# A change to a kernel

A Trainium2 kernel in Tile for eight cores. Each change is traced through the code before it is run; then its result is given, and at the end why.

## The inputs

From the reference program:

~~~python
D_MODEL = 1024
BATCH = 1
SEQ = 512
DEPTH = 1
D_MIX = D_MODEL
HEAD_DIM = 64
RWKV_HEADS = 6
D_RWKV = RWKV_HEADS * HEAD_DIM
DECAY_LORA = 64
AAA_LORA = 64
GATE_LORA = 128
RWKV_LNX_EPS = 64e-5
MOBA_HEADS = 6
D_MOBA = MOBA_HEADS * HEAD_DIM
MOBA_BLOCK = 256
MOBA_TOPK = 3
MOBA_QCHUNK = 32
GMLP_GROUPS = 4
D_GMLP = GMLP_GROUPS * HEAD_DIM
GMLP_CHUNK = 128
D_FF = ((8 * D_MODEL // 3 + 255) // 256) * 256
NORM_EPS = 1e-6
A_COLS = 3 * D_RWKV + DECAY_LORA + AAA_LORA + GATE_LORA
B_COLS = 3 * D_MOBA
C_COLS = 2 * D_GMLP
D_IN = A_COLS + B_COLS + C_COLS
kernel_name = "hymba_rwkv7_moba_gmlp_block"
_first_inputs = setup_float32
_narrow_inputs = setup_float32
~~~

The reference program's inputs, by name, type and shape, before any split over the cores:

~~~text
x: bfloat16 [1, 512, 1024]
pre_mix_g: bfloat16 [1, 1024]
w_in: bfloat16 [1, 1024, 3072]
rwkv_mu: bfloat16 [1, 1408]
rwkv_w0: bfloat16 [1, 384]
rwkv_w2: bfloat16 [1, 64, 384]
rwkv_a0: bfloat16 [1, 384]
rwkv_a2: bfloat16 [1, 64, 384]
rwkv_g2: bfloat16 [1, 128, 384]
rwkv_k_k: bfloat16 [1, 384]
rwkv_k_a: bfloat16 [1, 384]
rwkv_r_k: bfloat16 [1, 6, 64]
rwkv_lnx_g: bfloat16 [1, 384]
rwkv_lnx_b: bfloat16 [1, 384]
gmlp_ln_g: bfloat16 [1, 256]
gmlp_ln_b: bfloat16 [1, 256]
gmlp_w_s: bfloat16 [1, 4, 128, 128]
gmlp_b_s: bfloat16 [1, 4, 128]
w_out: bfloat16 [1, 1024, 1024]
post_mix_g: bfloat16 [1, 1024]
pre_ffn_g: bfloat16 [1, 1024]
w_ffn_in: bfloat16 [1, 1024, 5632]
w_ffn_out: bfloat16 [1, 2816, 1024]
post_ffn_g: bfloat16 [1, 1024]
~~~

## The kernel

This version passes the check below. Parts that the changes do not touch are left out, as marked.

~~~python
import math
from contextlib import ExitStack
import concourse.bass as bass
from concourse import mybir
BF = mybir.dt.bfloat16
F32 = mybir.dt.float32
AF = mybir.ActivationFunctionType
OP = mybir.AluOpType
AX = mybir.AxisListType
ALL = [list(range(8))]
def input_shard_spec():
    return {"w_ffn_out": (None, ("core_a", "core_b", "hbm"), None)}
def kernel(tc, ins, outs):
    nc = tc.nc
    V, S, P, T = nc.vector, nc.scalar, nc.gpsimd, nc.tensor
    with (
        ExitStack() as stack,
        tc.sbuf_pool(name="sb", bufs=1) as sb,
        tc.psum_pool(name="pa", bufs=3) as pa,
        tc.psum_pool(name="pb", bufs=2) as pb,
        tc.psum_pool(name="pd", bufs=1) as pd,
        tc.psum_pool(name="pc", bufs=2) as pc,
    ):
        def bank(pool, shape=None, dt=F32):
            return pool.tile(shape or [128, 512], dt, name="bank")
        def tl(name, shape, dt=BF, tag=None):
            return sb.tile(shape, dt, name=name, tag=tag or name)
        x_in = ins["x"][0]
        w_in = ins["w_in"][0]
        xs = [tl(f"x{i}", [128, 1024]) for i in range(4)]
        gcol = tl("gcol8", [8, 128])
        nc.sync.dma_start(out=xs[0][:], in_=x_in[0:128, :])
        nc.scalar.dma_start(out=xs[1][:], in_=x_in[128:256, :])
        nc.sync.dma_start(out=xs[2][:], in_=x_in[256:384, :])
        nc.scalar.dma_start(out=gcol[:], in_=ins["pre_mix_g"].rearrange("l (k p) -> (l k) p", p=128))
        nc.sync.dma_start(out=xs[3][:], in_=x_in[384:512, :])
        ident = tl("ident", [128, 128])
        V.memset(ident[:], 1.0)
        P.affine_select(out=ident[:], in_=ident[:], pattern=[[-1, 128]], compare_op=OP.is_equal, fill=0.0, base=0, channel_multiplier=1)
        mhalf = tl("mhalf", [128, 4], F32)
        V.memset(mhalf[:], -0.5)
        gpat = tl("gpat", [128, 3], F32)
        V.memset(gpat[:], 0.5)
        V.memset(gpat[:, 1:2], 0.0)
        prm = tl("prm", [32, 128])
        V.memset(prm[:], 0.0)
        pidp = nc.gpsimd.partition_id()
        tri = tl("tri", [128, 2, 128])
        V.memset(tri[:], 1.0)
        low = tl("low", [128, 128])
        V.memset(low[:], 1.0)
        blk8 = tl("blk8", [128, 128])
        V.memset(blk8[:], 1.0)
        cbias = tl("cbias", [128, 128])
        V.memset(cbias[:], 0.0)
        hT = tl("hT", [128, 8, 513])
        V.memset(hT[:, :, 0:1], 0.0)
        ones2 = tl("ones2", [128, 2])
        V.memset(ones2[:], 0.0)
        V.memset(ones2[0:64, 0:1], 1.0)
        V.memset(ones2[64:128, 1:2], 1.0)
        ones64 = tl("ones64", [128, 64])
        V.memset(ones64[:], 1.0)
# ... lines 64 to 69 left out
        L = tl("L", [128, 4, 65], F32)
# ... lines 71 to 77 left out
        def prow(eng, row, ap):
            n = ap.shape[0]
            eng.dma_start(
                out=prm[row : row + n, :].rearrange("p (a c) -> p a c", a=2),
                in_=ap.unsqueeze(1).broadcast_to([n, 2, 64]),
            )
# ... lines 84 to 95 left out
        def wcols(name, segs):
            width = sum(n for _, n in segs)
            t = tl(name, [128, 8, width])
            o = 0
            for start, n in segs:
                nc.sync.dma_start(
                    out=t[:, :, o : o + n],
                    in_=w_in[:, bass.ds(start, n)].rearrange("(k p) c -> p k c", p=128),
                )
                o += n
            return t
        w_k = wcols("w_k", [(384 + hd, 64)])
        w_r = wcols("w_r", [(0 + hd, 64)])
        prow(nc.sync, 9, ins["rwkv_k_a"][:, hs])
        prow(nc.sync, 10, rk_flat[:, hs])
        w_v = wcols("w_v", [(768 + hd, 64), (1408 + 768 + hd, 64)])
        wa2 = tl("wa2", [128, 2, 64])
        for e in range(2):
            nc.sync.dma_start(out=wa2[64 * e : 64 * e + 64, 0, :], in_=ins["rwkv_w2"][0][:, hs])
        for e in range(2):
            nc.sync.dma_start(out=wa2[64 * e : 64 * e + 64, 1, :], in_=ins["rwkv_a2"][0][:, hs])
        w_q = wcols("w_q", [(1408 + hd, 64), (1408 + 384 + hd, 64)])
        nc.sync.dma_start(out=wl[:, :, 128:256], in_=w_in[:, 1280:1408].rearrange("(k p) c -> p k c", p=128))
        g2 = tl("g2", [128, 64])
        nc.sync.dma_start(out=g2[:], in_=ins["rwkv_g2"][0][:, hs])
        lng = tl("lng", [128, 2, 64])
        nc.sync.dma_start(out=lng[:, 0, :], in_=ins["rwkv_lnx_g"][:, hs].broadcast_to([128, 64]))
        nc.sync.dma_start(out=lng[:, 1, :], in_=ins["rwkv_lnx_b"][:, hs].broadcast_to([128, 64]))
        wg = tl("wg", [128, 8, 384])
        gm = nc.sync.snap((pid % 2) * 128)
        for o, start in enumerate([gm + 2560, gm + 2816, 2944 - gm]):
            nc.sync.dma_start(out=wg[:, :, 128 * o : 128 * o + 128], in_=w_in[:, bass.ds(start, 128)].rearrange("(k p) c -> p k c", p=128))
        def rsqrt(name, ss, scale, eps, n=1):
            t = tl(name, [128, n], F32)
            V.tensor_scalar(out=t[:], in0=ss, scalar1=scale, scalar2=eps, op0=OP.mult, op1=OP.add)
            r = tl(name + "r", [128, n], F32)
            P.tensor_tensor(out=r[:], in0=t[:], in1=mhalf[:, 0:n], op=OP.pow)
            return r
        gps = bank(pc, [128, 8], BF)
        T.transpose(gps[:], gcol[:], ident[0:8, 0:8])
        gpre = tl("gpre", [128, 8], F32)
        ssx = tl("ssx", [128, 4, 2], F32)
        sq = tl("sqs", [128, 1, 1024])
        rt = tl("rt", [128, 4], F32)
        ri = tl("ri", [128, 4], F32)
        hps = [[bank(pa), bank(pa), bank(pa), bank(pd)], None]
        def h_tile(i):
            if i == 2:
                hps[1] = [bank(pb), bank(pb), bank(pc), bank(pc)]
            dg = tl(f"dg{i}", [128, 128])
            V.tensor_scalar(out=dg[:], in0=ident[:], scalar1=ri[:, i : i + 1], scalar2=32.0, op0=OP.mult, op1=OP.mult)
            for k in range(8):
                o = 256 * (k % 2) + 128 * (i % 2)
                T.matmul(hps[i // 2][k // 2][:, o : o + 128], xs[i][:, 128 * k : 128 * k + 128], dg[:], start=True, stop=True)
        def h_evac(u):
            for j in range(4):
                src = hps[u][j][:].rearrange("p (k t) -> p k t", k=2)
                dst = hT[:, 2 * j : 2 * j + 2, 1 + 256 * u : 257 + 256 * u]
                if j % 2 == 0:
                    V.tensor_tensor(out=dst, in0=src, in1=gpre[:, 2 * j : 2 * j + 2].unsqueeze(2).broadcast_to([128, 2, 256]), op=OP.mult)
                else:
                    for k in range(2):
                        S.activation(out=dst[:, k], in_=src[:, k], func=AF.Copy, scale=gpre[:, 2 * j + k : 2 * j + k + 1])
        def square(i):
            S.activation(out=sq[:, 0, 0:400], in_=xs[i][:, 0:400], func=AF.Square, accum_out=ssx[:, i, 0:1])
            V.tensor_tensor_reduce(out=sq[:, 0, 400:1024], in0=xs[i][:, 400:1024], in1=xs[i][:, 400:1024], scale=1.0, scalar=0.0, op0=OP.mult, op1=OP.add, accum_out=ssx[:, i, 1:2])
        def rinv(i):
            V.tensor_scalar(out=rt[:, i : i + 1], in0=ssx[:, i, 0:1], scalar1=ssx[:, i, 1:2], scalar2=1024e-6, op0=OP.add, op1=OP.add)
            P.tensor_tensor(out=ri[:, i : i + 1], in0=rt[:, i : i + 1], in1=mhalf[:, 0:1], op=OP.pow)
        mgb = tl("mgb", [128, 2, 2, 64])
        mlow = tl("mlow", [128, 2, 64])
        m8 = tl("m8", [128, 64])
        mn8 = tl("mn8", [128, 64])
        i2 = tl("i2", [128, 64])
        with tc.manual_schedule(engines={mybir.EngineType.DVE, mybir.EngineType.Pool}):
            square(0)
            square(1)
            rinv(0)
            square(2)
            rinv(1)
            h_tile(0)
            square(3)
            rinv(2)
            h_tile(1)
            rinv(3)
# ... lines 181 to 184 left out
            h_evac(1)
            P.affine_select(out=tri[:, 0, :], in_=tri[:, 0, :], pattern=[[1, 128]], compare_op=OP.is_gt, fill=0.0, base=0, channel_multiplier=-1)
            P.affine_select(out=tri[:, 1, :], in_=tri[:, 1, :], pattern=[[1, 128]], compare_op=OP.is_ge, fill=0.0, base=0, channel_multiplier=-1)
            P.affine_select(out=low[:], in_=low[:], pattern=[[-1, 128]], compare_op=OP.is_gt, fill=0.0, base=0, channel_multiplier=1)
            b8v = blk8[:].rearrange("p (b j) -> p b j", j=8)
            P.affine_select(out=b8v, in_=b8v, pattern=[[-8, 16], [0, 8]], compare_op=OP.is_ge, fill=0.0, base=0, channel_multiplier=1)
            P.affine_select(out=b8v, in_=b8v, pattern=[[8, 16], [0, 8]], compare_op=OP.is_ge, fill=0.0, base=7, channel_multiplier=-1)
            P.affine_select(out=cbias[:], in_=cbias[:], pattern=[[-1, 128]], compare_op=OP.is_ge, fill=-1e30, base=0, channel_multiplier=1)
            for p in range(2):
                q = slice(64 * p, 64 * p + 64)
# ... lines 195 to 224 left out
        grow = tl("grow", [4, 3, 256])
        for j, nm in enumerate(["post_mix_g", "pre_ffn_g", "post_ffn_g"]):
            nc.sync.dma_start(out=grow[:, j, :], in_=ins[nm].rearrange("l (q c) -> (l q) c", q=4))
        wf = tl("wf", [128, 8, 2, 352])
# ... lines 229 to 235 left out
        nc.sync.dma_start(out=wd[0:96, 2, :], in_=ins["w_ffn_out"][0][256:352, :])
        pps = bank(pc, [128, 32], BF)
        T.transpose(pps[:], prm[:], ident[0:32, 0:32])
        pcol = tl("pcol", [128, 32], F32)
        V.tensor_copy(out=pcol[:], in_=pps[:])
        V.memset(pcol[64:128, 2:3], 0.0)
        omu = tl("omu", [128, 6], F32)
        V.tensor_scalar(out=omu[:], in0=pcol[:, 0:6], scalar1=-1.0, scalar2=1.0, op0=OP.mult, op1=OP.add)
        half = tl("half", [128, 2], F32)
        V.tensor_scalar(out=half[:], in0=pcol[:, 6:8], scalar1=0.5, scalar2=None, op0=OP.mult)
        hka = tl("hka", [128, 2], F32)
        V.tensor_scalar(out=hka[:, 0:1], in0=pcol[:, 9:10], scalar1=0.5, scalar2=None, op0=OP.mult)
        V.tensor_scalar(out=hka[:, 1:2], in0=pcol[:, 9:10], scalar1=-0.5, scalar2=1.0, op0=OP.mult, op1=OP.add)
        k_k = pcol[:, 8:9]
        r_k = pcol[:, 10:11]
        def split_proj(w, cs, row):
            ps = bank(pa)
            for k in range(8):
                for e in range(2):
                    T.matmul(ps[64 * e : 64 * e + 64, 0:257], w[:, k, cs], hT[:, k, 256 * e : 256 * e + 257], start=(k == 0), stop=(k == 7))
            return ps
        def split_shift(ps, row):
            t = tl(f"sp{row}", [128, 256])
            S.activation(out=t[:], in_=ps[:, 1:257], func=AF.Copy, scale=omu[:, row : row + 1])
            o = tl(f"so{row}", [128, 256])
            V.scalar_tensor_tensor(out=o[:], in0=ps[:, 0:256], scalar=pcol[:, row : row + 1], in1=t[:], op0=OP.mult, op1=OP.add)
            return o
        def full_proj(pool, w, cs):
            ps = bank(pool)
            for k in range(8):
                T.matmul(ps[:], w[:, k, cs], hT[:, k, 1:513], start=(k == 0), stop=(k == 7))
            return ps
        def full_shift(ps, row):
            t = tl(f"fp{row}", [128, 512])
            S.activation(out=t[:], in_=ps[:], func=AF.Copy, scale=omu[:, row : row + 1])
            V.scalar_tensor_tensor(out=t[:, 1:512], in0=ps[:, 0:511], scalar=pcol[:, row : row + 1], in1=t[:, 1:512], op0=OP.mult, op1=OP.add)
            return t
# ... lines 273 to 278 left out
        S.activation(out=thw[:], in_=wdx[:], func=AF.Tanh)
        kx = split_shift(kps, 1)
        sqk = tl("sqk", [128, 256])
        S.activation(out=sqk[:], in_=kx[:], func=AF.Square, scale=k_k)
        rps = split_proj(w_r, c64, 0)
        zps = bank(pc, [128, 256])
        for e in range(2):
            q = slice(64 * e, 64 * e + 64)
            T.matmul(zps[q, :], wa2[q, 0, :], thw[q, :], start=True, stop=True)
        adx = split_shift(adp, 4)
        nps = bank(pc, [128, 4])
        for f in range(2):
            T.matmul(nps[:, 2 * f : 2 * f + 2], sqk[:, 128 * f : 128 * f + 128], ones2[:], start=True, stop=True)
        nmx = tl("nmx", [128, 4], F32)
        V.tensor_scalar(out=nmx[:], in0=nps[:], scalar1=1e-24, scalar2=None, op0=OP.max)
        nri = tl("nri", [128, 4], F32)
        P.tensor_tensor(out=nri[:], in0=nmx[:], in1=mhalf[:], op=OP.pow)
        tz = tl("tz", [128, 256], F32)
        S.activation(out=tz[:], in_=zps[:], func=AF.Tanh, scale=0.5, bias=half[:, 0:1])
        hc = -0.5 * math.exp(-0.5)
        V.tensor_scalar(out=dz[:, :, 1:65], in0=tz[:].rearrange("p (c t) -> p c t", c=4), scalar1=hc, scalar2=hc, op0=OP.mult, op1=OP.add)
        V.tensor_tensor_scan(out=L[:].rearrange("p c t -> p (c t)"), data0=lmask[:].rearrange("p c t -> p (c t)"), data1=dz[:].rearrange("p c t -> p (c t)"), initial=0.0, op0=OP.mult, op1=OP.add)
        vps = full_proj(pa, w_v, slice(0, 128))
        rx = split_shift(rps, 0)
        aps = bank(pc, [128, 256])
        for e in range(2):
            q = slice(64 * e, 64 * e + 64)
            T.matmul(aps[q, :], wa2[q, 1, :], adx[q, :], start=True, stop=True)
        ta = tl("ta", [128, 256])
        S.activation(out=ta[:], in_=aps[:], func=AF.Tanh, scale=0.5, bias=half[:, 1:2])
        eL = tl("eL", [128, 4, 65])
        S.activation(out=eL[:], in_=L[:], func=AF.Exp)
        emL = tl("emL", [128, 4, 64])
        S.activation(out=emL[:], in_=L[:, :, 1:65], func=AF.Exp, scale=-1.0)
        ndg = tl("ndg", [128, 4, 128])
        for c in range(4):
            V.tensor_scalar(out=ndg[:, c, :], in0=ident[:], scalar1=nri[:, c : c + 1], scalar2=None, op0=OP.mult)
        rb = bank(pc, [128, 256])
        for f in range(2):
            for e in range(2):
                T.matmul(rb[:, 128 * f : 128 * f + 128], hsel[:, e, :], ndg[:, 2 * f + e, :], start=(e == 0), stop=(e == 1))
        qps = full_proj(pd, w_q, slice(0, 128))
        f1 = tl("f1", [128, 256])
        V.tensor_scalar(out=f1[:], in0=ta[:], scalar1=hka[:, 0:1], scalar2=hka[:, 1:2], op0=OP.mult, op1=OP.add)
        kp = tl("kp", [128, 256])
        V.tensor_tensor(out=kp[:], in0=kx[:], in1=f1[:], op=OP.mult)
        ab = tl("ab", [128, 256])
        V.tensor_scalar(out=ab[:], in0=ta[:], scalar1=0.5, scalar2=0.5, op0=OP.mult, op1=OP.add)
        kkn = tl("kkn", [128, 256])
        V.scalar_tensor_tensor(out=kkn[:], in0=kx[:], scalar=k_k, in1=rb[:], op0=OP.mult, op1=OP.mult)
        bb = tl("bb", [128, 256])
        V.tensor_tensor(out=bb[:], in0=ab[:], in1=kkn[:], op=OP.mult)
        def v4(t):
            return t[:].rearrange("p (c t) -> p c t", c=4)
        XR = tl("XR", [128, 2, 2, 128])
        BT = tl("BT", [128, 2, 128])
        KT = tl("KT", [128, 2, 128])
        def q4(t):
            return t.rearrange("p h (q t) -> p h q t", q=2)
        def e4(t):
            return t.rearrange("p (h q) t -> p h q t", h=2)
        V.tensor_tensor(out=BT[:].rearrange("p h (q t) -> p (h q) t", q=2), in0=v4(bb), in1=emL[:], op=OP.mult)
        V.scalar_tensor_tensor(out=q4(XR[:, :, 0, :]), in0=e4(v4(kkn)), scalar=-1.0, in1=e4(eL[:, :, 0:64]), op0=OP.mult, op1=OP.mult)
        V.tensor_tensor(out=q4(XR[:, :, 1, :]), in0=e4(v4(rx)), in1=e4(eL[:, :, 1:65]), op=OP.mult)
        rcv = [tl(f"rcv{a}", [128, 8, 32]) for a in range(2)]
        gmr = tl("gmr", [128, 8, 32])
# ... lines 345 to 350 left out
        def send(dst, src, **pat):
            sem = sems.pop()
            cc.remote_dma_broadcast_einops(dst, src, remote_sem=sem, **pat)
            cc.wait_inc(sem, 16, acquire=[dst])
        HP = [slice(0, 64), slice(64, 128)]
        GB = [tl(f"GB{e}", [128, 2, 2, 64]) for e in range(2)]
        GK = [tl(f"GK{e}", [128, 2, 2, 64]) for e in range(2)]
        A = [tl(f"A{e}", [128, 2, 64]) for e in range(2)]
        R = [tl(f"R{e}", [128, 2, 128]) for e in range(2)]
        bktok = tl("bktok", [128, 2, 4, 64])
        vtok = tl("vtok", [128, 4, 129])
        V.memset(vtok[:, :, 128:129], 1.0)
        V.tensor_tensor(out=KT[:].rearrange("p h (q t) -> p (h q) t", q=2), in0=v4(kp), in1=emL[:], op=OP.mult)
        pools = [pa, pb]
        def gram(dst, lt, e):
            ps = bank(pools[e], [128, 2, 2, 64])
            for h in range(2):
                for p in range(2):
                    T.matmul(ps[HP[p], h], lt[HP[e], h, HP[p]], XR[HP[e], h, :, HP[p]], start=True, stop=True)
            V.tensor_tensor(out=dst[e][:], in0=ps[:], in1=mgb[:], op=OP.mult)
        def gram_a(e):
            ps = bank(pools[e], [128, 2, 64])
            for h in range(2):
                for p in range(2):
                    T.matmul(ps[HP[p], h], XR[HP[e], h, 0, HP[p]], BT[HP[e], h, HP[p]], start=True, stop=True)
            V.tensor_tensor(out=A[e][:], in0=ps[:], in1=mlow[:], op=OP.mult)
        def shared_transposes():
            eLC = tl("eLC", [128, 4], F32)
            for e in range(2):
                for p in range(2):
                    S.activation(out=eLC[HP[1 - p], 2 * e : 2 * e + 2], in_=L[HP[e], p::2, 64], func=AF.Exp)
            vx = full_shift(vps, 2)
            vtp = bank(pc, [128, 512], BF)
            for c in range(4):
                T.transpose(vtp[:, 128 * c : 128 * c + 128], vx[:, 128 * c : 128 * c + 128], ident[:])
            S.activation(out=vtok[:, :, 0:128], in_=vtp[:].rearrange("p (c j) -> p c j", c=4), func=AF.Copy)
            tps = bank(pc, [128, 2, 3, 128], BF)
            for f in range(2):
                T.transpose(tps[:, f, 0, :], XR[:, f, 0, :], ident[:])
                T.transpose(tps[:, f, 1, :], BT[:, f, :], ident[:])
                T.transpose(tps[:, f, 2, :], KT[:, f, :], ident[:])
            for e in range(2):
                S.activation(out=R[e][:, :, 64:128], in_=tps[:, :, 0, 64 * e : 64 * e + 64], func=AF.Copy)
            for j in range(2):
                S.activation(
                    out=bktok[:, j].rearrange("p (e h) c -> p h e c", e=2),
                    in_=tps[:, :, 1 + j, :].rearrange("p h (e c) -> p h e c", e=2),
                    func=AF.Copy,
                )
            return eLC
        def keys():
            yield
            gram(GK, KT, 0)
            gram(GK, KT, 1)
            yield
            key_part(0)
            key_part(1)
        def key_part(e):
            r1p = bank(pools[e], [128, 2, 64])
            for h in range(2):
                for p in range(2):
                    T.matmul(r1p[HP[p], h], GK[e][HP[p], h, 0, :], vtok[HP[p], 2 * e + h, 0:64], start=True, stop=True)
            S.activation(out=R[e][:, :, 0:64], in_=r1p[:], func=AF.Copy)
        qk = tl("qk", [64, 2, 512])
        yx = tl("yx", [128, 4, 128])
        def qk_proj():
            S.activation(out=qk[:, 0, :], in_=qps[0:64, :], func=AF.Copy)
            S.activation(out=qk[:, 1, :], in_=qps[64:128, :], func=AF.Copy)
        def moba(a):
            mx = tl(f"mx{a}", [128, 2], F32)
            for j in range(2):
                i = 2 * a + j
                n = 128 * (i + 1)
                ps = bank(pc)
                T.matmul(ps[:, 0:n], qk[:, 0, 128 * i : n], qk[:, 1, 0:n], start=True, stop=False)
                T.matmul(ps[:, 128 * i : n], ident[:], cbias[:], start=False, stop=True)
                V.tensor_reduce(out=mx[:, j : j + 1], in_=ps[:, 0:n], axis=AX.X, op=OP.max)
            nmax = tl(f"nmax{a}", [128, 2])
            V.tensor_scalar(out=nmax[:], in0=mx[:], scalar1=-1.0, scalar2=None, op0=OP.mult)
            yield
            mt = bank(pc, [2, 128], BF)
            T.transpose(mt[:], nmax[:], ident[:])
            nrow = tl(f"nrow{a}", [2, 2, 128])
            V.tensor_tensor(out=nrow[:], in0=mt[:].unsqueeze(1).broadcast_to([2, 2, 128]), in1=ident[0:2, 0:2].unsqueeze(2).broadcast_to([2, 2, 128]), op=OP.mult)
            nflat = nrow[:].rearrange("p i t -> p (i t)")
            yield
            pts = {}
            for u in range(a + 1):
                ps = bank(pc)
                o = 0
                for b in (2 * u, 2 * u + 1):
                    q0 = max(256 * a, 128 * b)
                    n = 256 * a + 256 - q0
                    T.matmul(ps[:, o : o + n], qk[:, 1, 128 * b : 128 * b + 128], qk[:, 0, q0 : q0 + n], start=True, stop=False)
                    T.matmul(ps[:, o : o + n], ones4[0:2, :], nflat[:, q0 - 256 * a : 256], start=False, stop=(u < a))
                    if u == a:
                        T.matmul(ps[:, o : o + 128], cbias[:], ident[:], start=False, stop=True)
                    pts[b] = (u, o - (q0 - 256 * a))
                    o += n
                pt = tl(f"pt{a}{u}", [128, o])
                S.activation(out=pt[:], in_=ps[:, 0:o], func=AF.Exp, scale=0.125)
                for b in (2 * u, 2 * u + 1):
                    pts[b] = (pt, pts[b][1])
                yield
            mo = bank(pc, [128, 2, 65])
            for j in range(2):
                i = 2 * a + j
                for b in range(i + 1):
                    pt, o = pts[b]
                    T.matmul(mo[:, j, :], pt[:, o + 128 * j : o + 128 * j + 128], vtok[:, b, 64:129], start=(b == 0), stop=(b == i))
            rec = tl(f"rec{a}", [128, 2], F32)
            V.reciprocal(out=rec[:], in_=mo[:, :, 64])
            V.tensor_tensor(out=yx[:, 2 * a : 2 * a + 2, 64:128], in0=mo[:, :, 0:64], in1=rec[:].unsqueeze(2).broadcast_to([128, 2, 64]), op=OP.mult)
            yield
        P.affine_select(out=wsp[:], in_=wsp[:], pattern=[[0, 2], [-1, 128]], compare_op=OP.is_ge, fill=0.0, base=0, channel_multiplier=1)
        snd2 = tl("snd2", [128, 8, 32])
        def gmlp():
            wtp = bank(pd, [128, 2, 128], BF)
            for g in range(2):
                T.transpose(wtp[:, g, :], wsp[:, g, :], ident[:])
            wst = tl("wst", [128, 2, 128])
            S.activation(out=wst[:], in_=wtp[:], func=AF.Copy)
            yield
            gp = bank(pd)
            for k in range(8):
                T.matmul(gp[:, 0:256], hq[:, k, :], wg[:, k, 128:384], start=(k == 0), stop=(k == 7))
                if k % 2:
                    yield
            for k in range(8):
                T.matmul(gp[:, 256:384], wg[:, k, 0:128], hq[:, k, :], start=(k == 0), stop=(k == 7))
                if k % 4 == 3:
                    yield
            ps = gp[:, 0:384]
            ga = tl("ga", [128, 384], F32)
            S.activation(out=ga[:], in_=ps, func=AF.Square)
            V.tensor_scalar(out=ga[:], in0=ga[:], scalar1=0.044715, scalar2=1.0, op0=OP.mult, op1=OP.add)
            yield
            V.tensor_tensor(out=ga[:], in0=ps, in1=ga[:], op=OP.mult)
            S.activation(out=ga[:], in_=ga[:], func=AF.Tanh, scale=math.sqrt(2.0 / math.pi))
            yield
            go2 = tl("go2", [128, 384], F32)
            V.scalar_tensor_tensor(out=go2[:], in0=ga[:], scalar=1.0, in1=ps, op0=OP.add, op1=OP.mult)
            bst = tl("bst", [128, 6], F32)
            V.bn_stats(out=bst[:], in_=go2[:, 0:256])
            mv = tl("mv", [128, 2], F32)
            V.bn_aggr(out=mv[:], in_=bst[:])
            gr = rsqrt("gr", mv[:, 1:2], 1.0, 4e-6)
            yield
            gvn = tl("gvn", [128, 128])
            V.tensor_scalar(out=gvn[:], in0=go2[:, 0:128], scalar1=mv[:, 0:1], scalar2=gr[:], op0=OP.subtract, op1=OP.mult)
            V.tensor_tensor(out=gvn[:], in0=gvn[:], in1=gl[:, 0, :], op=OP.mult)
            V.tensor_tensor(out=gvn[:], in0=gvn[:], in1=gl[:, 1, :], op=OP.add)
            yield
            for e in range(2):
                T.matmul(gp[HP[e], 384:512], gvn[:, HP[e]], wst[:, e, :], start=True, stop=True)
            spa = tl("spa", [128, 128], F32)
            V.tensor_tensor(out=spa[:], in0=gp[:, 384:512], in1=bsp[:], op=OP.add)
            for h in range(2):
                V.scalar_tensor_tensor(out=snd2[:, 4 * h : 4 * h + 4, :].rearrange("p r t -> p (r t)"), in0=spa[:], scalar=gsel[:, h : h + 1], in1=go2[:, 256:384], op0=OP.mult, op1=OP.mult)
            yield
        gate = tl("gate", [128, 4, 64])
        G1 = tl("G1", [128, 4, 64])
        G2 = tl("G2", [128, 4, 64])
        def gating():
            ps = bank(pd)
            for k in range(8):
                T.matmul(ps[:], wl[:, k, 128:256], hT[:, k, 1:513], start=(k == 0), stop=(k == 7))
                yield
            l2 = tl("l2", [128, 512])
            l2s = tl("l2s", [128, 512])
            S.activation(out=l2[:], in_=ps[:], func=AF.Copy, scale=omu[:, 5:6])
            S.activation(out=l2s[:, 0:511], in_=ps[:, 0:511], func=AF.Copy, scale=pcol[:, 5:6])
            V.tensor_tensor(out=l2[:, 1:512], in0=l2[:, 1:512], in1=l2s[:, 0:511], op=OP.add)
            tg = tl("tg", [128, 512])
            S.activation(out=tg[:], in_=l2[:], func=AF.Tanh, scale=0.5)
            V.tensor_scalar(out=tg[:], in0=tg[:], scalar1=0.5, scalar2=0.5, op0=OP.mult, op1=OP.add)
            gp = bank(pc, [128, 256])
            for c in range(4):
                T.matmul(gp[:, 64 * c : 64 * c + 64], tg[:, 128 * c : 128 * c + 128], g2[:], start=True, stop=True)
            S.activation(out=gate[:], in_=gp[:].rearrange("p (c i) -> p c i", c=4), func=AF.Copy)
            rkk = tl("rkk", [128, 256])
            P.tensor_tensor(out=rkk[:], in0=rx[:], in1=kp[:], op=OP.mult)
            rk2 = tl("rk2", [128, 2])
            V.tensor_scalar(out=rk2[:], in0=ones2[:], scalar1=r_k, scalar2=None, op0=OP.mult)
            bp = bank(pc, [128, 2, 2])
            for f in range(2):
                T.matmul(bp[:, f, :], rkk[:, 128 * f : 128 * f + 128], rk2[:], start=True, stop=True)
            bon = tl("bon", [128, 4])
            V.tensor_copy(out=bon[:].rearrange("p (e f) -> p f e", e=2), in_=bp[:])
            P.tensor_tensor(out=G1[:], in0=gate[:], in1=lng[:, 0, :].unsqueeze(1).broadcast_to([128, 4, 64]), op=OP.mult)
            P.tensor_tensor(out=G2[:], in0=vtok[:, :, 0:64], in1=bon[:].unsqueeze(2).broadcast_to([128, 4, 64]), op=OP.mult)
            P.tensor_tensor(out=G2[:], in0=G2[:], in1=lng[:, 1, :].unsqueeze(1).broadcast_to([128, 4, 64]), op=OP.add)
            P.tensor_tensor(out=G2[:], in0=G2[:], in1=gate[:], op=OP.mult)
        J32 = tl("J32", [128, 4, 32], F32)
        selq = tl("selq", [4, 4, 32])
        J = J32[:].rearrange("p q t -> p (q t)")
        gains = tl("gains", [128, 3, 256], F32)
        s3 = tl("s3", [128, 2], F32)
        scr = tl("scr", [128, 2, 256])
        x1 = [tl(f"x1{a}", [128, 256], F32) for a in range(2)]
        def tail_constants():
            j32 = tl("j32", [128, 32], F32)
            V.tensor_reduce(out=j32[:], in_=ident[:].rearrange("p (q t) -> p t q", q=4), axis=AX.X, op=OP.add)
            V.tensor_copy(out=J32[:], in_=j32[:].unsqueeze(1).broadcast_to([128, 4, 32]))
            V.tensor_copy(out=selq[:], in_=ident[0:4, 0:4].unsqueeze(2).broadcast_to([4, 4, 32]))
            for a in range(2):
                S.activation(out=scr[:, a, :], in_=xo[:, a, :], func=AF.Square, accum_out=s3[:, a : a + 1])
            for j0, j1 in ((0, 2), (2, 3)):
                yield
                ps = bank(pd)
                n = 256 * (j1 - j0)
                T.matmul(ps[:, 0:n], selq[:].rearrange("p q t -> p (q t)"), grow[:, j0:j1, :].rearrange("p j c -> p (j c)"), start=True, stop=True)
                S.activation(out=gains[:, j0:j1, :].rearrange("p j c -> p (j c)"), in_=ps[:, 0:n], func=AF.Copy)
            yield
        def b2(m):
            return m[:].unsqueeze(1).broadcast_to([128, 2, 64])
        def prod(name, e, l, r, eng, add=None, mask=None, w=64, one=False):
            ps = bank(pools[e], [128, 2, w])
            pe_add = add is not None and eng is S
            for h in range(2):
                for p in range(2):
                    q = HP[p]
                    T.matmul(ps[q, h], l[q, h, :], r[q, h, :], start=True, stop=not pe_add)
                    if pe_add:
                        T.matmul(ps[q, h], ident[q, q], add[q, h, :], start=False, stop=True)
            t = tl(f"{name}{e}", [128, 2, w])
            if one:
                V.tensor_tensor(out=t[:], in0=ps[:], in1=b2(i2), op=OP.add)
            elif mask is not None:
                V.tensor_tensor(out=t[:], in0=ps[:], in1=b2(mask), op=OP.mult)
            elif eng is S:
                S.activation(out=t[:], in_=ps[:], func=AF.Copy)
            elif add is not None:
                V.tensor_tensor(out=t[:], in0=ps[:], in1=add[:], op=OP.add)
            else:
                V.tensor_copy(out=t[:], in_=ps[:])
            return t
        def plus_one(name, e, m):
            t = tl(f"{name}{e}", [128, 2, 64])
            P.tensor_tensor(out=t[:], in0=m[:], in1=b2(i2), op=OP.add)
            return t
        def solve_low(e):
            Ae = A[e][:]
            ATe = GB[e][:, :, 0, :]
            A8 = tl(f"A8{e}", [128, 2, 64])
            A8T = tl(f"A8T{e}", [128, 2, 64])
            V.tensor_tensor(out=A8[:], in0=Ae, in1=b2(m8), op=OP.mult)
            V.tensor_tensor(out=A8T[:], in0=ATe, in1=b2(m8), op=OP.mult)
            A2 = prod("A2", e, A8T, A8, S)
            A2T = prod("A2T", e, A8, A8T, V)
            IA8 = tl(f"IA8{e}", [128, 2, 64])
            IA8T = tl(f"IA8T{e}", [128, 2, 64])
            V.tensor_tensor(out=IA8T[:], in0=A8T[:], in1=b2(i2), op=OP.add)
            V.tensor_tensor(out=IA8[:], in0=A8[:], in1=b2(i2), op=OP.add)
            yield
            W = prod("W", e, IA8T, A2, S, add=IA8)
            A4T = prod("A4T", e, A2, A2T, V)
            WT = prod("WT", e, A2, IA8T, V, add=IA8T)
            yield
            return prod("DT", e, W, A4T, V, add=WT)
        def solve_high(e, DT):
            Ae = A[e][:]
            N1T = prod("N1T", e, Ae, DT, V, mask=mn8)
            v0 = prod("v0", e, DT, R[e], S, w=128)
            yield
            N1 = prod("N1", e, DT, Ae, V, mask=mn8)
            I1T = plus_one("I1T", e, N1T)
            yield
            N2T = prod("N2T", e, N1, N1T, V)
            v1 = prod("v1", e, I1T, v0, S, w=128)
            yield
            I2T = plus_one("I2T", e, N2T)
            N2 = prod("N2", e, N1T, N1, S)
            yield
            I4T = prod("I4T", e, N2, N2T, V, one=True)
            v2 = prod("v2", e, I2T, v1, S, w=128)
            yield
            UQ_[e] = prod("UQ", e, I4T, v2, S, w=128)
        UQ_ = [None, None]
        st = [None]
        RQs = [None, None]
        def states(e):
            U = UQ[e]
            mn = bank(pools[e], [128, 2, 64])
            nn = bank(pools[e], [128, 2, 64])
            for h in range(2):
                tt = 2 * e + h
                for p in range(2):
                    q = HP[p]
                    o = nn[HP[1 - p], h]
                    T.matmul(o, bktok[q, 0, tt, :], U[q, h, 0:64], start=True, stop=False)
                    T.matmul(o, bktok[q, 1, tt, :], vtok[q, tt, 0:64], start=False, stop=True)
                    o = mn[q, h]
                    T.matmul(o, U[q, h, 64:128], bktok[q, 0, tt, :], start=True, stop=True)
            M = tl(f"M{e}", [128, 2, 64])
            V.tensor_tensor(out=M[:], in0=mn[:], in1=b2(i2), op=OP.add)
            D = tl(f"D{e}", [128, 2, 64], F32)
            for h in range(2):
                S.activation(out=D[:, h], in_=nn[:, h], func=AF.Copy, scale=eLC[:, 2 * e + h : 2 * e + h + 1])
            rq = bank(pools[e], [128, 2, 64])
            for h in range(2):
                for p in range(2):
                    q = HP[p]
                    T.matmul(rq[q, h], U[q, h, 64:128], GB[e][q, h, 1, :], start=True, stop=False)
                    T.matmul(rq[q, h], ident[:, HP[e]], XR[:, h, 1, q], start=False, stop=True)
            RQ = tl(f"RQ{e}", [128, 2, 64])
            S.activation(out=RQ[:], in_=rq[:], func=AF.Copy)
            RQs[e] = RQ
            yield
            for h in range(2):
                for p in range(2):
                    c = 4 * e + 2 * h + p
                    if c == 7:
                        break
                    q, qn = HP[p], HP[1 - p]
                    sn = tl(f"st{c + 1}", [128, 64])
                    if c == 0:
                        V.tensor_copy(out=sn[qn], in_=D[qn, h])
                    else:
                        ps = bank(pools[e], [128, 64])
                        T.matmul(ps[qn], M[q, h], st[c][q], start=True, stop=True)
                        V.scalar_tensor_tensor(out=sn[qn], in0=ps[qn], scalar=eLC[qn, 2 * e + h : 2 * e + h + 1], in1=D[qn, h], op0=OP.mult, op1=OP.add)
                    st.append(sn)
                    yield
        snd = [tl(f"snd{a}", [128, 8, 32]) for a in range(2)]
        def outputs(e):
            U, RQ = UQ[e], RQs[e]
            y = bank(pools[e], [128, 2, 64])
            for h in range(2):
                for p in range(2):
                    c, q, o = 4 * e + 2 * h + p, HP[p], y[HP[p], h]
                    T.matmul(o, GB[e][q, h, 1, :], U[q, h, 0:64], start=True, stop=False)
                    T.matmul(o, GK[e][q, h, 1, :], vtok[q, 2 * e + h, 0:64], start=False, stop=(c == 0))
                    if c:
                        T.matmul(o, RQ[q, h], st[c][q], start=False, stop=True)
            bst = tl(f"ybst{e}", [128, 2, 6], F32)
            mv = tl(f"ymv{e}", [128, 2, 2], F32)
            for h in range(2):
                V.bn_stats(out=bst[:, h], in_=y[:, h])
            for h in range(2):
                V.bn_aggr(out=mv[:, h], in_=bst[:, h])
            yr = rsqrt(f"yrs{e}", mv[:, :, 1], 1.0, 64e-5, 2)
            yield
            yc = tl(f"yc{e}", [128, 2, 64])
            for h in range(2):
                V.tensor_scalar(out=yc[:, h], in0=y[:, h], scalar1=mv[:, h, 0:1], scalar2=yr[:, h : h + 1], op0=OP.subtract, op1=OP.mult)
            V.tensor_tensor(out=yc[:], in0=yc[:], in1=G1[:, 2 * e : 2 * e + 2], op=OP.mult)
            V.tensor_tensor(out=yx[:, 2 * e : 2 * e + 2, 0:64], in0=yc[:], in1=G2[:, 2 * e : 2 * e + 2], op=OP.add)
            yield
        def exchange(e):
            yt = bank(pools[e], [128, 2, 128], BF)
            for h in range(2):
                T.transpose(yt[:, h], yx[:, 2 * e + h, :], ident[:])
            V.tensor_copy(out=snd[e][:].rearrange("p r t -> p (r t)"), in_=yt[:].rearrange("p h t -> p (h t)"))
            send(rcv[e][:], snd[e][:], rearrange="R p S f -> S p R f")
        def post(a):
            mix = bank(pools[a], [128, 256])
            slots = [(rcv[a][:, k, :], k) for k in range(6)] + [(gmr[:, 4 * a + j, :], 6 + j % 2) for j in range(4)]
            for j, (lhs, k) in enumerate(slots):
                for q in range(4):
                    T.matmul(mix[32 * q : 32 * q + 32, :], lhs, wo[:, k, 256 * q : 256 * q + 256], start=(j == 0), stop=(j == 9), tile_position=(0, 32 * q))
                if j in (5, 9):
                    yield
            sa = tl(f"sa{a}", [128, 4], F32)
            mg = tl(f"mg{a}", [128, 256], F32)
            V.tensor_tensor(out=mg[:], in0=mix[:], in1=gains[:, 0, :], op=OP.mult)
            S.activation(out=scr[:, a, :], in_=mix[:], func=AF.Square, accum_out=sa[:, 0:1])
            sc2 = tl(f"sc2{a}", [128, 256])
            V.tensor_tensor_reduce(out=sc2[:], in0=mg[:], in1=xo[:, a, :], scale=2.0, scalar=0.0, op0=OP.mult, op1=OP.add, accum_out=sa[:, 1:2])
            S.activation(out=scr[:, a, :], in_=mg[:], func=AF.Square, accum_out=sa[:, 2:3])
            V.tensor_copy(out=sa[:, 3:4], in_=s3[:, a : a + 1])
            yield
            ps = bank(pools[a], [128, 4])
            T.matmul(ps[:], J, sa[:], start=True, stop=True)
            ss = tl(f"ss{a}", [128, 4], F32)
            V.tensor_copy(out=ss[:], in_=ps[:])
            rm = rsqrt(f"rm{a}", ss[:, 0:1], 1.0 / 1024, 1e-6)
            yield
            t1 = tl(f"t1{a}", [128, 1], F32)
            V.scalar_tensor_tensor(out=t1[:], in0=ss[:, 2:3], scalar=rm[:], in1=ss[:, 1:2], op0=OP.mult, op1=OP.add)
            t2 = tl(f"t2{a}", [128, 1], F32)
            V.scalar_tensor_tensor(out=t2[:], in0=t1[:], scalar=rm[:], in1=ss[:, 3:4], op0=OP.mult, op1=OP.add)
            r2 = rsqrt(f"r2{a}", t2[:], 1.0 / 1024, 1e-6)
            yield
            h2 = tl(f"h2{a}", [128, 256])
            V.scalar_tensor_tensor(out=x1[a][:], in0=mg[:], scalar=rm[:], in1=xo[:, a, :], op0=OP.mult, op1=OP.add)
            V.tensor_tensor(out=h2[:], in0=x1[a][:], in1=gains[:, 1, :], op=OP.mult)
            yield
            dg2 = tl(f"dg2{a}", [128, 128])
            V.tensor_scalar(out=dg2[:], in0=ident[:], scalar1=r2[:], scalar2=None, op0=OP.mult)
            hp2 = bank(pools[a], [128, 2, 4, 32])
            for b in range(2):
                T.matmul(hp2[:, b].rearrange("p q t -> p (q t)"), h2[:, 128 * b : 128 * b + 128], dg2[:], start=True, stop=True)
            yield
            hsn = tl(f"hsn{a}", [128, 2, 128])
            for b in range(2):
                src = hp2[:, b].rearrange("p q t -> p (q t)")
                if b:
                    V.tensor_copy(out=hsn[:, b], in_=src)
                else:
                    S.activation(out=hsn[:, b], in_=src, func=AF.Copy)
                send(hall[a][:, b], hsn[:, b], repeat="R p c -> S p R c")
            yield
        ov = outs[0][0].rearrange("(a r t) c -> a t r c", r=8, a=2)
        acts = [None, None]
        obs = [None, None]
        def ffn_in(a):
            act = acts[a] = tl(f"act{a}", [128, 3, 256])
            for m in range(3):
                n = 128 if m < 2 else 96
                ps = bank(pa, [128, 2, 256])
                for e in range(2):
                    for j in range(8):
                        b, q = j // 4, j % 4
                        T.matmul(ps[0:n, e, :], wf[:, 2 * q + b, e, 128 * m : 128 * m + n], hall[a][:, b, :, 32 * q : 32 * q + 32], start=(j == 0), stop=(j == 7))
                    yield
                sg = tl(f"sg{a}{m}", [128, 256])
                S.activation(out=sg[0:n], in_=ps[0:n, 0, :], func=AF.Silu)
                V.tensor_tensor(out=act[0:n, m, :], in0=sg[0:n], in1=ps[0:n, 1, :], op=OP.mult)
                yield
        def ffn_out(a):
            act = acts[a]
            fs = tl(f"fs{a}", [128, 8, 256])
            banks = [bank(pool, [128, 2, 256]) for pool in (pc, pc, pa, pa)]
            for s, ms in ((0, (0, 1)), (0, (2,)), (1, (0, 1, 2))):
                for s2, ps in enumerate(banks):
                    tok = 32 * (2 * s2 + s)
                    for m in ms:
                        n = 128 if m < 2 else 96
                        for q in range(4):
                            T.matmul(ps[32 * q : 32 * q + 32, s, :], act[0:n, m, tok : tok + 32], wd[0:n, m, 256 * q : 256 * q + 256], start=(m == 0), stop=(m == 2), tile_position=(0, 32 * q))
                    if s:
                        if s2 % 2:
                            V.tensor_copy(out=fs[:, 2 * s2 : 2 * s2 + 2, :], in_=ps[:])
                        else:
                            S.activation(out=fs[:, 2 * s2 : 2 * s2 + 2, :], in_=ps[:], func=AF.Copy)
            send(fr[a][0][:], fs[:], rearrange="R p S f -> S p R f")
        def ffn_out_halves(a):
            act = acts[a]
            for hc, pools_ in enumerate(((pc, pc, pa, pa), (pd, pb, pb, pa))):
                fs = tl(f"fs{a}{hc}", [128, 8, 128])
                banks = [bank(pool, [128, 2, 128]) for pool in pools_]
                steps = ((0, (0, 1)), (0, (2,)), (1, (0, 1, 2))) if hc == 0 else ((0, (0, 1, 2)), (1, (0, 1, 2)))
                for s, ms in steps:
                    for s2, ps in enumerate(banks):
                        tok = 32 * (2 * s2 + s)
                        for m in ms:
                            n = 128 if m < 2 else 96
                            for q in range(4):
                                c0 = 256 * q + 128 * hc
                                T.matmul(ps[32 * q : 32 * q + 32, s, :], act[0:n, m, tok : tok + 32], wd[0:n, m, c0 : c0 + 128], start=(m == 0), stop=(m == 2), tile_position=(0, 32 * q))
                        if s:
                            if s2 % 2:
                                V.tensor_copy(out=fs[:, 2 * s2 : 2 * s2 + 2, :], in_=ps[:])
                            else:
                                S.activation(out=fs[:, 2 * s2 : 2 * s2 + 2, :], in_=ps[:], func=AF.Copy)
                send(fr[a][hc][:], fs[:], rearrange="R p S f -> S p R f")
        def final(a):
            fp = bank(pb, [128, 256])
            n = 256 // len(fr[a])
            for h, part in enumerate(fr[a]):
                for r in range(8):
                    T.matmul(fp[:, n * h : n * h + n], ident[:], part[:, r, :], start=(r == 0), stop=(r == 7))
            sf = tl(f"sf{a}", [128, 1], F32)
            S.activation(out=scr[:, a, :], in_=fp[:], func=AF.Square, accum_out=sf[:])
            fg = tl(f"fg{a}", [128, 256], F32)
            V.tensor_tensor(out=fg[:], in0=fp[:], in1=gains[:, 2, :], op=OP.mult)
            yield
            ps = bank(pb, [128, 1])
            T.matmul(ps[:], J, sf[:], start=True, stop=True)
            rf = rsqrt(f"rf{a}", ps[:], 1.0 / 1024, 1e-6)
            ob = tl(f"ob{a}", [128, 256])
            V.scalar_tensor_tensor(out=ob[:], in0=fg[:], scalar=rf[:], in1=x1[a][:], op0=OP.mult, op1=OP.add)
            obs[a] = ob
            yield
        def gather(a):
            for h in range(2):
                p = slice(64 * h, 64 * h + 64)
                send(oall[a][p], obs[a][p], repeat="R p c -> S p R c")
                for q in (2 * h, 2 * h + 1):
                    eng = nc.scalar if a and q % 2 else nc.sync
                    eng.dma_start(out=ov[a, :, :, 256 * q : 256 * q + 256], in_=oall[a][32 * q : 32 * q + 32, :, :])
        def together(*gens):
            live, done = list(enumerate(gens)), {}
            while live:
                for k, g in list(live):
                    try:
                        next(g)
                    except StopIteration as r:
                        done[k] = r.value
                        live.remove((k, g))
            return [done[k] for k in range(len(gens))]
        for e in range(2):
            gram_a(e)
            gram(GB, BT, e)
        wbank = []
        def go(order):
            for name in order.replace(" ", ""):
                if name == "#":
                    if not wbank:
                        wbank.append(bank(pd, [128, 256]))
                    T.matmul(wbank[0][:], ident[:], xs[0][:, 0:256], start=True, stop=True)
                else:
                    next(G[name], None)
        gd = gating()
        G = dict(x=moba(0), m=gmlp(), c=tail_constants())
        def some(name, n):
            for _ in range(n):
                yield next(G[name], None)
        def fill():
            yield from gd
            yield from some("x", 2)
            yield from some("m", 5)
            yield from some("c", 1)
        eLC = shared_transposes()
        DT = together(solve_low(0), solve_low(1), keys())
        qk_proj()
        together(solve_high(0, DT[0]), solve_high(1, DT[1]), fill())
        UQ = UQ_
        E = mybir.EngineType
        stack.enter_context(tc.manual_schedule(engines={E.PE, E.Activation, E.DVE, E.Pool}))
        G.update(s=states(0), t=states(1), o=outputs(0), p=outputs(1), y=moba(1), u=post(0), v=post(1), f=ffn_in(0), g=ffn_in(1), j=final(0), k=final(1))
        go("s s m s m s o m s x m o x m")
        exchange(0)
        go("m t m")
        send(gmr[:], snd2[:], rearrange="R p S f -> S p R f")
        go("c t y c u y u t u y u t p y u u #### u p y u")
        exchange(1)
        S.activation(out=scr[:, 0, 0:1], in_=s3[:, 0:1], func=AF.Silu)
        go("###### f vv v ff f v f v f f v f v f v")
        ffn_out(0)
        go("g g g g g g j g j g g")
        ffn_out_halves(1)
        gather(0)
        go("k k")
        gather(1)
~~~

## The check

Each version is built for the chip and then run in the instruction-level simulator with its race detector on. The run must end, and the outputs must be finite and agree with the reference within bounds. A version can fail by a data race, a semaphore race, a deadlock, NaN or inf, wrong values, a read of memory that it has not written, or a refusal by the build. The simulator fills memory that was never written with NaN and refuses most reads of bytes that still belong to an earlier tile. Tile gives a tile its slot at its first write; tiles of one tag take their slots in the order in which the code first writes them, while other ready work may be reordered; a deadlock over slots is found when the kernel is built.

## Change 1, to the kernel above

~~~diff
--- before.py
+++ after.py
@@ -16,7 +16,8 @@
     with (
         ExitStack() as stack,
         tc.sbuf_pool(name="sb", bufs=1) as sb,
-        tc.psum_pool(name="pa", bufs=3) as pa,
+        tc.psum_pool(name="pa", bufs=2) as pa,
+        tc.psum_pool(name="pw", bufs=1) as pw,
         tc.psum_pool(name="pb", bufs=2) as pb,
         tc.psum_pool(name="pd", bufs=1) as pd,
         tc.psum_pool(name="pc", bufs=2) as pc,
@@ -138,7 +139,7 @@
         sq = tl("sqs", [128, 1, 1024])
         rt = tl("rt", [128, 4], F32)
         ri = tl("ri", [128, 4], F32)
-        hps = [[bank(pa), bank(pa), bank(pa), bank(pd)], None]
+        hps = [[bank(pa), bank(pa), bank(pw), bank(pd)], None]
         def h_tile(i):
             if i == 2:
                 hps[1] = [bank(pb), bank(pb), bank(pc), bank(pc)]
@@ -512,7 +513,7 @@
         G1 = tl("G1", [128, 4, 64])
         G2 = tl("G2", [128, 4, 64])
         def gating():
-            ps = bank(pd)
+            ps = bank(pc)
             for k in range(8):
                 T.matmul(ps[:], wl[:, k, 128:256], hT[:, k, 1:513], start=(k == 0), stop=(k == 7))
                 yield
@@ -520,18 +521,21 @@
             l2s = tl("l2s", [128, 512])
             S.activation(out=l2[:], in_=ps[:], func=AF.Copy, scale=omu[:, 5:6])
             S.activation(out=l2s[:, 0:511], in_=ps[:, 0:511], func=AF.Copy, scale=pcol[:, 5:6])
+            yield
             V.tensor_tensor(out=l2[:, 1:512], in0=l2[:, 1:512], in1=l2s[:, 0:511], op=OP.add)
             tg = tl("tg", [128, 512])
             S.activation(out=tg[:], in_=l2[:], func=AF.Tanh, scale=0.5)
+            rkk = tl("rkk", [128, 256])
+            P.tensor_tensor(out=rkk[:], in0=rx[:], in1=kp[:], op=OP.mult)
+            yield
+            rk2 = tl("rk2", [128, 2])
+            V.tensor_scalar(out=rk2[:], in0=ones2[:], scalar1=r_k, scalar2=None, op0=OP.mult)
             V.tensor_scalar(out=tg[:], in0=tg[:], scalar1=0.5, scalar2=0.5, op0=OP.mult, op1=OP.add)
+            yield
             gp = bank(pc, [128, 256])
             for c in range(4):
                 T.matmul(gp[:, 64 * c : 64 * c + 64], tg[:, 128 * c : 128 * c + 128], g2[:], start=True, stop=True)
             S.activation(out=gate[:], in_=gp[:].rearrange("p (c i) -> p c i", c=4), func=AF.Copy)
-            rkk = tl("rkk", [128, 256])
-            P.tensor_tensor(out=rkk[:], in0=rx[:], in1=kp[:], op=OP.mult)
-            rk2 = tl("rk2", [128, 2])
-            V.tensor_scalar(out=rk2[:], in0=ones2[:], scalar1=r_k, scalar2=None, op0=OP.mult)
             bp = bank(pc, [128, 2, 2])
             for f in range(2):
                 T.matmul(bp[:, f, :], rkk[:, 128 * f : 128 * f + 128], rk2[:], start=True, stop=True)
@@ -541,6 +545,7 @@
             P.tensor_tensor(out=G2[:], in0=vtok[:, :, 0:64], in1=bon[:].unsqueeze(2).broadcast_to([128, 4, 64]), op=OP.mult)
             P.tensor_tensor(out=G2[:], in0=G2[:], in1=lng[:, 1, :].unsqueeze(1).broadcast_to([128, 4, 64]), op=OP.add)
             P.tensor_tensor(out=G2[:], in0=G2[:], in1=gate[:], op=OP.mult)
+            yield
         J32 = tl("J32", [128, 4, 32], F32)
         selq = tl("selq", [4, 4, 32])
         J = J32[:].rearrange("p q t -> p (q t)")
@@ -617,15 +622,17 @@
             I1T = plus_one("I1T", e, N1T)
             yield
             N2T = prod("N2T", e, N1, N1T, V)
+            N2 = prod("N2", e, N1T, N1, V)
+            yield
             v1 = prod("v1", e, I1T, v0, S, w=128)
-            yield
             I2T = plus_one("I2T", e, N2T)
-            N2 = prod("N2", e, N1T, N1, S)
             yield
             I4T = prod("I4T", e, N2, N2T, V, one=True)
+            yield
             v2 = prod("v2", e, I2T, v1, S, w=128)
             yield
             UQ_[e] = prod("UQ", e, I4T, v2, S, w=128)
+            yield
         UQ_ = [None, None]
         st = [None]
         RQs = [None, None]
@@ -787,7 +794,7 @@
             send(fr[a][0][:], fs[:], rearrange="R p S f -> S p R f")
         def ffn_out_halves(a):
             act = acts[a]
-            for hc, pools_ in enumerate(((pc, pc, pa, pa), (pd, pb, pb, pa))):
+            for hc, pools_ in enumerate(((pc, pc, pa, pa), (pd, pb, pb, pw))):
                 fs = tl(f"fs{a}{hc}", [128, 8, 128])
                 banks = [bank(pool, [128, 2, 128]) for pool in pools_]
                 steps = ((0, (0, 1)), (0, (2,)), (1, (0, 1, 2))) if hc == 0 else ((0, (0, 1, 2)), (1, (0, 1, 2)))
@@ -848,39 +855,33 @@
             for name in order.replace(" ", ""):
                 if name == "#":
                     if not wbank:
-                        wbank.append(bank(pd, [128, 256]))
+                        wbank.append(bank(pw, [128, 256]))
                     T.matmul(wbank[0][:], ident[:], xs[0][:, 0:256], start=True, stop=True)
                 else:
                     next(G[name], None)
-        gd = gating()
-        G = dict(x=moba(0), m=gmlp(), c=tail_constants())
+        G = dict(x=moba(0), m=gmlp(), c=tail_constants(), g=gating())
         def some(name, n):
             for _ in range(n):
                 yield next(G[name], None)
-        def fill():
-            yield from gd
-            yield from some("x", 2)
-            yield from some("m", 5)
-            yield from some("c", 1)
         eLC = shared_transposes()
-        DT = together(solve_low(0), solve_low(1), keys())
         qk_proj()
-        together(solve_high(0, DT[0]), solve_high(1, DT[1]), fill())
+        DT = together(solve_low(0), solve_low(1), keys(), some("g", 8))
         UQ = UQ_
         E = mybir.EngineType
         stack.enter_context(tc.manual_schedule(engines={E.PE, E.Activation, E.DVE, E.Pool}))
-        G.update(s=states(0), t=states(1), o=outputs(0), p=outputs(1), y=moba(1), u=post(0), v=post(1), f=ffn_in(0), g=ffn_in(1), j=final(0), k=final(1))
-        go("s s m s m s o m s x m o x m")
+        G.update(a=solve_high(0, DT[0]), b=solve_high(1, DT[1]), s=states(0), t=states(1), o=outputs(0), p=outputs(1), y=moba(1), u=post(0), v=post(1), f=ffn_in(0), h=ffn_in(1), j=final(0), k=final(1))
+        go("a b a b g # a b m a b g m a b g m a b m a b # g")
+        go("s m m s x s m s o m s x x m o x m")
         exchange(0)
         go("m t m")
         send(gmr[:], snd2[:], rearrange="R p S f -> S p R f")
-        go("c t y c u y u t u y u t p y u u #### u p y u")
+        go("c c t y c u y u t u y u t p y u u #### u p y u")
         exchange(1)
         S.activation(out=scr[:, 0, 0:1], in_=s3[:, 0:1], func=AF.Silu)
         go("###### f vv v ff f v f v f f v f v f v")
         ffn_out(0)
-        go("g g g g g g j g j g g")
+        go("h h h h j h h j h h h")
+        gather(0)
         ffn_out_halves(1)
-        gather(0)
         go("k k")
         gather(1)
~~~

### Trace

1. The diff, hunk by hunk.
 - Pools: `pa` goes from 3 banks to 2, and a new `pw` has 1.
 - `hps[0]`: the third bank comes from `pw`.
 - `gating`: `ps` moves from `pd` to `pc`; four yields are added; `rkk` and `rk2` move up.
 - `solve_high`: `N2` moves up and is evacuated by V; `v1`, `v2` and the yields are re-placed, with a last yield after `UQ`.
 - `ffn_out_halves`: the last bank comes from `pw`.
 - `wbank` moves from `pd` to `pw`; `gating` becomes `G["g"]`; `fill` goes; `qk_proj` runs before the solves.
 - `solve_high` runs under the manual schedule as `a`, `b`; `ffn_in(1)` is renamed `h`; the order strings change; `gather(0)` precedes `ffn_out_halves(1)`.

2. PSUM total: 2 + 1 + 2 + 1 + 2 = 8 banks. The Trainium skill gives 8 banks of 2 KiB per partition, and every tile is at most 512 fp32. It fits exactly. `hps[0]` holds pa, pa, pw, pd at once, within each pool.

3. Does `pa` with two slots starve before the solves? `rps` is code-later than `kps` and `adp`; the projections that open those are in the omitted lines 273 to 278. Their printed evacuations (`kx`, `adx`) need only the tile itself, `omu` and `pcol`, and no later `pa` tile. `vps` stays live until `vx` in `shared_transposes`, while `gram_a(0)` and `gram(GB, BT, 0)` are coded earlier. One slot serves the grams once `rx` has read `rps`. `vx` waits on no gram, and this stretch is not manually ordered, so it can run even if a gram waits on `vps`. No cycle.

4. `pc` in the solve_low stretch. `vtp` and `tps` are first written before `gating`'s `ps`, and their evacuations do not need `ps`. `some("g", 8)` performs eight `next` calls: k=0, with `start=True`, through k=7, with `stop=True`. Nothing else takes `pc` until `g` resumes. Nothing else shares that bank, so `first_mm` clears no other group.

5. The remaining `g` calls. The first new string has four: call 1 writes `l2`, `l2s` and ends the reads of `ps`; call 2 adds, takes Tanh into `tg`, and writes `rkk`; call 3 writes `rk2` and rescales `tg`; call 4 opens `gp` and `bp` on `pc` and writes `gate`, `bon`, `G1`, `G2`. At call 4 `ps` is finished, so at most two `pc` tiles live. `rkk` reads `rx` and `kp`, both SBUF, legal for Pool and written long before. `G2` reads `vtok`, written in `shared_transposes`. `outputs(0)` reads `G1`, `G2` only in the second string, so the writer is traced first.

6. Does `solve_high` finish before `states` reads `UQ[e]`? It has seven yields: (N1T, v0), (N1, I1T), (N2T, N2), (v1, I2T), (I4T), (v2), (UQ). The string "a b a b g # a b m a b g m a b g m a b m a b # g" has seven `a` and seven `b`. The seventh stores `UQ_[e]`, and `UQ = UQ_` is the same list. `DT` now has four entries; indices 0 and 1 remain the solve_low results. Inputs: `v1` needs `I1T` and `v0` (trips 2 and 1); `I4T` needs `N2`, `N2T` (trip 3); `v2` needs `I2T`, `v1` (trip 4); `UQ` needs `I4T`, `v2`. All precede. The product order is unchanged, and V copying `N2` out of PSUM to bf16 SBUF is legal.

7. Manual order is now on for the solves; it is safe if a tile's last reader precedes, in code, the write that reuses its slot. Each `prod` evacuates before returning, so there is never more than one unread tile per pool there. `states(0)`: `mn` and `nn` are open together, both read before `rq` is written: two slots suffice, as `pb` already showed with two for e=1.

8. Held `pa` tiles later. `outputs(0)` holds `y` over "o m s x x m o"; that single `s` opens one `ps`: 2 live. `post(0)` holds `mix` while only y, t and c run (pc, pb, pd). `ffn_in(0)` holds one. `ffn_out(0)` opens pc, pc, pa, pa after all nine `f`: 2 live. `ffn_out_halves(1)` opens pc, pc, pa, pa, then pd, pb, pb, pw after the first half's copies. No third `pa` tile is ever needed.

9. `pd` and `pw`. `gmlp` takes `wtp` at m 1 and `gp` from m 2 to m 12. The only other manual-stretch taker before the last half is `tail_constants`. Its first `c` opens no bank; its second is after `go("m t m")`. Does gmlp reach 12? 4 + 6 + 2 = 12, its twelve yields, with `snd2` written on the twelfth, before the send. So `gp` is free. `wbank` takes `pw` at the first `#`, after `hps[0][2]` has been evacuated; its last matmul precedes the `pw` tile of `ffn_out_halves`, both on TensorE. The Trainium skill says MATMULs complete in program order. Had `wbank` stayed on `pd`, `gp` would have met it; it did not.

10. Other counts. `x`: 1 + 2 + 1 = 4, moba(0)'s yields, before `exchange(0)` reads `yx`. `s`: 5, and the first `o` follows the fourth, when `st[3]` exists. `t`: 1 + 3 = 4, so `st[7]` exists before the first `p`. `c`: 3, before the first `u` reads `gains`, `s3`. `y`: 5; `u`: 8; `v`: 8; `f`: 9. `h`: 4 + 2 + 3 = 9, so `acts[1]` is complete. `j`: 2, so `obs[0]` is set before `gather(0)`. No later string holds a stale `g`.

11. `gather(0)` earlier. It sends `obs[0]` and reads `oall[0]`; its `send` pops a semaphore and waits with `acquire=[dst]`. The number of sends is unchanged; only which semaphore each takes differs, alike on all cores. The making of `sems` is in omitted lines. Could cores wait in a ring? `final(0)` needs `fr[0]`, sent by each core in `ffn_out(0)`, before any wait for `oall[0]`; the `oall[0]` sends need nothing from `ffn_out_halves(1)`. Every core reaches them. `fr[1]` is then sent before `k` reads it. The output DMAs for a=0 go on `nc.sync`, after the acquire.

12. `final(0)` interleaved earlier with `h`: `fp` on `pb` is read by `sf` and `fg` in its first trip, then `ps` opens; `h` uses `pa`. Disjoint banks, and `pb`'s earlier `post(1)` tiles are all evacuated by v 8.

13. Weighing. `qk_proj` before the solves only frees `pd` sooner and writes `qk` ahead of moba. SBUF gains no tile. The riskiest new access is `gating`'s `ps` held in `pc` across the change to manual order; it closes with the two `l2`/`l2s` activations at `g` call 1, before `gp` and `bp` and before any `x`. The next is `pa` at two slots, closed by the counts in steps 7 and 8. No fault was found; the forecast is that the version passes, with the unprinted semaphore list as the remaining doubt.

Verdict before the run: it passes the check (chance of passing: 88 in 100).

### Result

The version passed the check.

## Why change 1 passed

A near version read memory that it had not written, or went out of bounds:

~~~text
concourse.bass_interp.WorkerFailure: Worker process crashed during simulation: 1 (exit code 1), 2 (exit code 1), 3 (exit code 1), 5 (exit code 1), 6 (exit code 1), 7 (exit code 1), 8 (exit code 1)
Worker 1 raised RuntimeError: Attempt to read data for sbuf tensor gains_544 (id: 117) accessed memory that's uninitialized
(The other workers' errors are in this exception's `raised`, and on stderr.)
~~~

From that version to this one:

~~~diff
--- before.py
+++ after.py
@@ -876,5 +876,5 @@
         go("m t m")
         send(gmr[:], snd2[:], rearrange="R p S f -> S p R f")
-        go("c t y c u y u t u y u t p y u u #### u p y u")
+        go("c c t y c u y u t u y u t p y u u #### u p y u")
         exchange(1)
         S.activation(out=scr[:, 0, 0:1], in_=s3[:, 0:1], func=AF.Silu)
~~~

The easiest place to break was the number of times `tail_constants()` is advanced. It has three yields: one at the top of each trip of `for j0, j1 in ((0, 2), (2, 3))`, and one after the loop. The first `next` writes `J32`, `selq` and `s3`. The second writes `gains[:, 0:2, :]`, and only the third writes `gains[:, 2:3, :]`.

The kernel before the change took its first step in `fill()` with `some("c", 1)`, and two more from the order string "c t y c u …". The change removes `fill()`, so the string must supply all three. `go("c c t y c u y u t u y u t p y u u #### u p y u")` does, and the third `c` precedes the first `u`.

The near version kept "c t y c u", which makes two calls. `post` reads rows 0 and 1, which are written by then. `final` reads `gains[:, 2, :]`, which no executed instruction writes. The message names `gains_544` as uninitialized; it does not name the reader, likely the multiply into `fg` in `final(0)`.

The rule comes from the code, since a generator's instructions exist only if `next` reaches them, and from the check, which refuses unwritten memory. The moved `x`, `m` and `g` steps also add up: 4, 12, and 8 + 4 = 12.

On a chip. No chip run of this version is shown, and a pass in the simulator leaves that open.

The trace in hindsight. The forecast was right. Step 10 decided it, with "`c`: 3, before the first `u` reads `gains`, `s3`". It gives the total without running the three yields or naming `final` as the reader of row 2; the code supplies that link, and the near run shows only that part of `gains` was unwritten. Recounted, its other totals hold.

Step 9 has one loose aside: "Had `wbank` stayed on `pd`, `gp` would have met it". The first `#` precedes the first `m`, so `wtp` would have met it first; that version was not run. Step 6 is false in "The product order is unchanged": `N2` is now made before `v1`, which is harmless because `N2` does not read `v1`. Step 8 lists `c` among what runs while `mix` is held, but no `c` follows the first `u`. In step 10 the first `u` reads neither `gains` nor `s3`; the third one does. In step 11 `send` does not itself wait: `cc.wait_inc` as called here only declares the count, and this core's later accesses of `dst` wait for it.

Step 3 rested on the left-out projection lines and step 11 on the left-out making of `sems`; the pass settles both for the simulator only.

To carry over. When a change removes a helper that advanced shared generators, recount each generator's `next` calls against its yields, and check that the call writing each slice comes before that slice's first reader.
